# A change to a kernel

A Trainium2 kernel in raw Bass. Each change is traced through the code before it is run; then its result is given, and at the end why.

## The inputs

From the reference program:

~~~python
D_MODEL = 1024
BATCH = 1
SEQ = 256
DEPTH = 2
GRID_W = 64
N_HEADS = 8
KV_HEADS = 2
HEAD_DIM = 64
Q_PER_KV = N_HEADS // KV_HEADS
AXIS_DIM = HEAD_DIM // 2
ROPE_THETA = 10000.0
Q_BLOCK = 128
Q_DIM = N_HEADS * HEAD_DIM
KV_DIM = KV_HEADS * HEAD_DIM
CONV_CH = D_MODEL // 2
CONV_WIDTH = 31
IN_PROJ_DIM = Q_DIM + 2 * KV_DIM + 2 * CONV_CH
MIX_DIM = Q_DIM + CONV_CH
POOL_WINDOWS = (2, 4, 8, 16)
POOL_GROUPS = len(POOL_WINDOWS)
POOL_GC = D_MODEL // POOL_GROUPS
FFN_DIM = 2816
N_EXPERTS = 8
TOP_K = 2
EXPERT_DIM = 3584
PLE_DIM = 256
EPS = 1e-6
kernel_name = "hybrid_attn_conv_pool_moe_encoder"
_drawn_inputs = setup_inputs
def setup_inputs(seed: int = 0) -> dict:
    key = jax.random.key(seed)
    ks = iter(jax.random.split(key, 40))
    n_even = (DEPTH + 1) // 2
    n_odd = DEPTH // 2
    f32 = jnp.float32
    def nrm(shape, scale):
        return jax.random.normal(next(ks), shape, f32) * scale
    def gain(shape):
        return 1.0 + 0.05 * jax.random.normal(next(ks), shape, f32)
    return {
        "x": nrm((BATCH, SEQ, D_MODEL), 1.0),
        "p": nrm((DEPTH, BATCH, SEQ, PLE_DIM), 1.0),
        "norm_mix": gain((DEPTH, D_MODEL)),
        "norm_ffn": gain((DEPTH, D_MODEL)),
        "w_in": nrm((n_even, D_MODEL, IN_PROJ_DIM), D_MODEL ** -0.5),
        "q_norm": gain((n_even, HEAD_DIM)),
        "k_norm": gain((n_even, HEAD_DIM)),
        "conv_w": nrm((n_even, CONV_WIDTH, CONV_CH), CONV_WIDTH ** -0.5),
        "conv_b": nrm((n_even, CONV_CH), 0.02),
        "conv_ln_g": gain((n_even, CONV_CH)),
        "conv_ln_b": nrm((n_even, CONV_CH), 0.02),
        "w_out": nrm((n_even, MIX_DIM, D_MODEL), MIX_DIM ** -0.5),
        "ffn_wg": nrm((n_even, D_MODEL, FFN_DIM), D_MODEL ** -0.5),
        "ffn_wu": nrm((n_even, D_MODEL, FFN_DIM), D_MODEL ** -0.5),
        "ffn_wd": nrm((n_even, FFN_DIM, D_MODEL), FFN_DIM ** -0.5),
        "pool_w": nrm((n_odd, POOL_GROUPS, POOL_GC, POOL_GC), POOL_GC ** -0.5),
        "pool_scale": gain((n_odd, D_MODEL)),
        "router_w": nrm((n_odd, D_MODEL, N_EXPERTS), D_MODEL ** -0.5),
        "moe_wg": nrm((n_odd, N_EXPERTS, D_MODEL, EXPERT_DIM), D_MODEL ** -0.5),
        "moe_wu": nrm((n_odd, N_EXPERTS, D_MODEL, EXPERT_DIM), D_MODEL ** -0.5),
        "moe_wd": nrm((n_odd, N_EXPERTS, EXPERT_DIM, D_MODEL), EXPERT_DIM ** -0.5),
        "ple_norm": gain((DEPTH, D_MODEL)),
        "ple_gate_w": nrm((DEPTH, D_MODEL, D_MODEL), D_MODEL ** -0.5),
        "ple_proj": nrm((DEPTH, PLE_DIM, D_MODEL), PLE_DIM ** -0.5),
    }
def setup_inputs(seed=0):
    import zlib
    import numpy as np
    out = dict(_drawn_inputs(seed))
    spreads = {}
    factors = {'q_norm': 5.538, 'k_norm': 8.0, 'conv_b': 2.82, 'conv_ln_b': 3.522, 'ple_norm': 2.721}
    for name, (base, spread) in spreads.items():
        noise = np.random.default_rng([zlib.crc32(name.encode()), seed]).standard_normal(out[name].shape)
        drawn = base * np.exp(spread * noise) if base else spread * noise
        out[name] = __import__('jax').numpy.asarray(drawn.astype(out[name].dtype))
    for name, factor in factors.items():
        out[name] = (out[name] * factor).astype(out[name].dtype)
    return out
~~~

## The kernel

This version passes the check below. Parts that the changes do not touch are left out, as marked.

~~~python
import concourse.bass as bass
import numpy as np
from concourse import mybir
F32 = mybir.dt.float32
F32R = mybir.dt.float32r
I32 = mybir.dt.int32
U32 = mybir.dt.uint32
ALU = mybir.AluOpType
ACT = mybir.ActivationFunctionType
AX = mybir.AxisListType
P = 128
D = 1024
SEQ = 256
T = SEQ // P
KT = D // P
GRID_W = 64
HEADS, KV_HEADS, HEAD_DIM = 8, 2, 64
HALF = HEAD_DIM // 2
QK = (HEADS + KV_HEADS) * HEAD_DIM
CONV_CH, CONV_W = 512, 31
# ... lines 21 to 28 left out
ROWS = 4
PIECE = 1024
CHUNK = 4 * PIECE
RING = 7
AHEAD = 4
# ... lines 34 to 37 left out
C_IDENT, C_IOTA, C_MEAN, C_ONES, C_BEFORE, C_COS, C_SIN, C_TOKEN, C_ROW, C_END = 0, 128, 256, 384, 512, 640, 704, 768, 770, 778
# ... lines 39 to 61 left out
        if j >= 1:
            out.append(("moe_wd", j - 1))
    return out
# ... lines 65 to 70 stand in the diff
PE_TAPS = tuple((3, k) for k in range(CONV_W)) + tuple((2, k) for k in range(SHARED, CONV_W))
EARLY_TAPS = tuple((c, k) for k in range(EARLY_ROWS) for c in range(2))
LATE_PAIRS = tuple((c, k) for k in range(EARLY_ROWS, CONV_W) for c in range(2))
LATE_TAPS = sorted([((n + 0.5) / len(LATE_PAIRS), t) for n, t in enumerate(LATE_PAIRS)]
# ... lines 75 to 82 left out
ND, NX = len(DENSE), len(EXPERT)
GROUPS = EF // COLS
XP = 4 * NX
# ... lines 86 to 99 left out
    before = [m for m in range(n) if slot_of(m) == slot_of(n)]
    return FIRST[before[-1] + 1] if before else None
XSLOT = [slot_of(ND + i) for i in range(NX)]
XFILL = [sum(dmas_of(m) for m in range(1, ND) if slot_of(m) == XSLOT[i]) + 1 + sum(XSLOT[q] == XSLOT[i] for q in range(i))
         for i in range(NX)]
# ... lines 105 to 110 stand in the diff
def last_chunk(q):
    return max(i for i in range(NL) if LPIECE[i] <= q)
def kernel_program(nc, a, out):
    def sb(name, shape, dt=F32):
        return nc.alloc_sbuf_tensor(name, shape, dt)
    def sem(name):
        return nc.alloc_semaphore(name)
    ring = sb("ring", [P, RING, CHUNK])
    hi_ring = sb("hi_ring", [P, AHEAD, PIECE], F32R)
    lo_ring = sb("lo_ring", [P, AHEAD, PIECE], F32R)
    xT_hi = sb("xT_hi", [P, KT, SEQ], F32R)
    xT_lo = sb("xT_lo", [P, KT, SEQ], F32R)
    mT_hi = sb("mT_hi", [P, KT, SEQ], F32R)
    mT_lo = sb("mT_lo", [P, KT, SEQ], F32R)
    h = sb("h", [P, T, D])
    tok = sb("tok", [P, T, D])
    misc = sb("misc", [P, 2048])
    spread = sb("spread", [P, SEQ], F32R)
# ... lines 129 to 152 left out
    ident = cst[:, C_IDENT:C_IOTA]
# ... lines 154 to 198 left out
    pT_hi, pT_lo = p_views(mT_hi), p_views(mT_lo)
# ... lines 200 to 209 left out
    y_hi = [xT_hi[:, 4 * c:4 * c + 4, P:SEQ] for c in range(2)]
    y_lo = [xT_lo[:, 4 * c:4 * c + 4, P:SEQ] for c in range(2)]
    x_rows = nc.dram_tensor("x_rows", (SEQ, D), F32, kind="Internal").ap()
    y_rows = nc.dram_tensor("y_rows", (BLOCKS * P, D), F32, kind="Internal").ap()
    Y = nc.alloc_psum_tensor("Y", [P, 4, 512], F32)
    G = nc.alloc_psum_tensor("G", [P, 4, 512], F32)
    G8 = G[:, :, :].rearrange("p b (k n) -> p (b k) n", k=2)
    Y8 = Y[:, :, :].rearrange("p b (k n) -> p (b k) n", k=2)
    p_bank = [G8[:, 2:4, :], G8[:, 6:8, :]]
    xg_hi, xg_lo = xT_hi[:, :, 0:P], xT_lo[:, :, 0:P]
    xg_bank = (G[:, 3, :], Y[:, 2, :])
    aT_hi = mT_hi[:, :, 0:P].rearrange("p (b f) n -> p b f n", b=2)
    aT_lo = mT_lo[:, :, 0:P].rearrange("p (b f) n -> p b f n", b=2)
    slot_in = [sem(f"slot_in{i}") for i in range(RING)]
    hi_done, lo_done, pe_piece = sem("hi_done"), sem("lo_done"), sem("pe_piece")
    cst_in, vec_in, qk_gain_in = sem("cst_in"), sem("vec_in"), sem("qk_gain_in")
    first_in = [sem(f"first_in{s}") for s in range(4)]
# ... lines 227 to 233 stand in the diff
    qkv_copied, qk_ss, qk_std, qk_rot = sem("qkv_copied"), sem("qk_ss"), sem("qk_std"), sem("qk_rot")
    qk_tr, qk_tr_copied = sem("qk_tr"), sem("qk_tr_copied")
    sig_done, glu_done, pads_set = sem("sig_done"), sem("glu_done"), sem("pads_set")
# ... lines 237 to 246 left out
    ptok_tr, p_hi, p_lo, sig_gate, gated = sem("ptok_tr"), sem("p_hi"), sem("p_lo"), sem("sig_gate"), sem("gated")
    gate_add, half_sq, bias_set, band_scaled = sem("gate_add"), sem("half_sq"), sem("bias_set"), sem("band_scaled")
    pool_scaled, pooled = sem("pool_scaled"), sem("pooled")
    bank_done = sem("bank_done")
# ... lines 251 to 261 left out
    y_out, rows_made, pair_add = sem("y_out"), sem("rows_made"), sem("pair_add")
# ... lines 263 to 265 left out
    last_hi, last_lo, last_piece = sem("last_hi"), sem("last_lo"), sem("last_piece")
# ... lines 267 to 269 left out
    yhi_done, ylo_done, scat_mm = sem("yhi_done"), sem("ylo_done"), sem("scat_mm")
    chain_v = sem("chain_v")
    stored = sem("stored")
    w_in = a["w_in"][0].rearrange("(k p) n -> p k n", p=P)
    def dense_source(name, kind, j, pieces):
        if name == "w_in":
            c0, n = {"q": (0, 512), "kv": (512, 256)}[kind]
# ... lines 277 to 284 left out
        rows = m[j * ROWS * P:(j * ROWS + pieces) * P, :]
# ... lines 286 to 296 left out
    def _(sp):
        def load(n_slot, src, rows, width):
            dst = ring[:, n_slot, 0:rows * width].rearrange("p (r n) -> p r n", r=rows)
# ... lines 300 to 302 left out
        def load_ab(n, first, last, done):
            dst = ring[:, slot_of(n), :].rearrange("p (k h n) -> p k h n", k=KT, h=2)
            for half in range(2):
                at = 768 + half * CONV_CH + DENSE[n][2] * 256
# ... lines 307 to 321 left out
        def expert_loads(first, last, base):
            with sp.Fori(first, last) as it:
                for i, (name, j) in enumerate(EXPERT):
                    before = PB + 4 * (i - RING + 1) if i >= RING else FIRST[ND - RING + i + 1]
                    sp.wait_ge(lo_done, it * XP + before)
# ... lines 327 to 337 left out
        def last_load(i):
            src, rows, width = last_source(i)
            dst = ring[:, LSLOT[i], 0:rows * width].rearrange("p (r n) -> p r n", r=rows)
            sp.dma_start(dst, src).then_inc(last_in[LSLOT[i]] if i else slot_in[LSLOT[i]], 16)
        def last_head(done):
            for i in range(RING + 1):
                sp.wait_ge(lo_done, PB + done * XP + 4 * (i - RING + 1))
                last_load(i)
        expert_loads(0, MAIN, 0)
        sp.wait_ge(tabs_done, 1)
        n_most = sp.value_load(most[0:1, 0:1])
        with sp.If(n_most > P):
            expert_loads(MAIN, ITERS, MAIN)
            last_head(ITERS)
        with sp.Else():
            last_head(MAIN)
        for i in range(RING + 1, NL):
# ... lines 355 to 364 stand in the diff
        act.dma_start(vec[:, :], a["vectors"]).then_inc(vec_in, 16)
        def hi(n, chunk_sem=None, value=None, where=None):
            if chunk_sem is not None:
                act.wait_ge(chunk_sem, value)
            act.activation(hi_ring[:, n % AHEAD, :], where, ACT.Copy).then_inc(hi_done, 1)
        did = [0]
        def hi_upto(last):
            while did[0] <= min(last, PB - 1):
                n = did[0]
                c = max(m for m in range(ND) if FIRST[m] <= n)
                s = slot_of(c)
                if n >= AHEAD:
                    act.wait_ge(pe_piece, n - AHEAD + 1)
                if n >= PB - 2:
                    act.wait_ge(pool_scaled, 2 + 3 * (n - PB + 2))
                off = (n - FIRST[c]) * PIECE
                filled, value = (slot_in[s], 16 * fills_of(c)) if c else (first_in[n], 32)
                hi(n, filled, value, ring[:, s, off:off + PIECE])
                did[0] += 1
            for q in range(max(did[0] - PB, 0), last - PB + 1):
                act.wait_ge(pe_piece, PB + q - AHEAD + 1)
                hi(PB + q, slot_in[XSLOT[0]], 16 * XFILL[0], ring[:, XSLOT[0], q * PIECE:(q + 1) * PIECE])
                did[0] += 1
        def norm(i):
            act.activation(std[:, i, 0:1], eps[:, 0:1], ACT.Sqrt).then_inc(warm, 1)
            act.wait_ge(warm, i + 1)
            for t in range(T):
                act.wait_ge(h_ready, T * i + t + 1) if i else act.wait_ge(x_in[t], 16)
                act.activation(tok[:, t, :], h[:, t, :], ACT.Square, accum_out=ss[:, i, t:t + 1]).then_inc(ss_done, 1)
                act.wait_ge(ss_done, T * i + t + 1)
                act.activation(std[:, i, t:t + 1], ss[:, i, t:t + 1], ACT.Sqrt, bias=eps[:, 0:1], scale=1.0 / D).then_inc(std_done, 1)
        def norm_hi(i, bank=G8):
            for k in range(KT):
                act.wait_ge(tr_done, KT * i + (k | 1) + 1)
                act.activation(xT_hi[:, k, :], bank[:, k, :], ACT.Copy, scale=gains[:, i, k:k + 1]).then_inc(nhi_done, 1)
# ... lines 400 to 435 left out
        for u in range(2):
            half = slice(u * HEAD_DIM, (u + 1) * HEAD_DIM)
# ... lines 438 to 443 left out
        for i in range(HEADS + 2):
# ... lines 445 to 462 left out
            if i >= 3 and i % 2 == 1:
                c = (i - 3) // 2
                act.wait_ge(o_done, c + 1)
                act.activation(mT_hi[:, c, :], G[:, c % 2, 0:SEQ], ACT.Copy).then_inc(o_hi, 1)
        act.wait_ge(conv_mm, 1)
        act.activation(conv[:, 3, :], G[:, 3, 0:SEQ], ACT.Identity, bias=conv_b[:, 3:4]).then_inc(conv_out, 1)
        act.wait_ge(cent_done, 1)
        act.activation(ln_sq, conv, ACT.Square).then_inc(sq_done, 1)
        hi_upto(14 + AHEAD)
        act.wait_ge(var_mm, 1)
        act.activation(ln_std, G[:, 1, 0:SEQ], ACT.Sqrt, bias=eps[:, 0:1]).then_inc(lnstd_done, 1)
        act.wait_ge(lnn_done, 1)
        for c in range(CT + 1):
            if c < CT:
                act.activation(ln_out[:, c, :], conv[:, c, :], ACT.Silu, bias=ln_b[:, c:c + 1], scale=ln_g[:, c:c + 1]).then_inc(silu_c, 1)
            if c:
# ... lines 479 to 486 stand in the diff
        act.activation(factor_row, Y[:, 0, 0:SEQ], ACT.Copy).then_inc(factor_out, 1)
        def p_high(i):
            act.wait_ge(ptok_tr, i + 1)
            act.activation(pT_hi[i], p_bank[i].rearrange("p k (t n) -> p k t n", t=T), ACT.Copy).then_inc(p_hi, 1)
# ... lines 491 to 495 left out
        for n in range(6, ND):
# ... lines 497 to 507 left out
            if name == "ffn_wu":
                act.wait_ge(fmul, j + 1)
                b = 4 * (j % 2)
                act.activation(mT_hi[:, b:b + f, :], ffn_act[:, 0:f, :], ACT.Copy).then_inc(fhi, 1)
        def gate(gate_end):
            act.activation(unused[:, 0:1], eps[:, 0:1], ACT.Sigmoid)
            act.wait_ge(rstd_done, T * 3)
            for b in range(2 * T):
                t, c = b // 2, slice((b % 2) * 512, (b % 2 + 1) * 512)
                if b < 2 * T - 1:
                    act.wait_ge(bank_done, 3 * 2 + b + 1)
                else:
                    act.wait_ge(pe_piece, gate_end)
                act.activation(tok[:, t, c], Y[:, b, :], ACT.Sigmoid, scale=rstd[:, 2, t:t + 1]).then_inc(sig_gate, 1)
                if b == 2 * T - 1:
                    act.activation(std[:, 3, 0:1], eps[:, 0:1], ACT.Sqrt).then_inc(warm, 1)
                    act.wait_ge(warm, 4)
                    act.wait_ge(bias_set, 1)
                    act.activation(std[:, 3, 0:1], ss_half[:, 0, 1:2], ACT.Sqrt, bias=half_bias[:, 0:1], scale=1.0 / D).then_inc(std_done, 1)
                act.wait_ge(gate_add, b + 1)
                act.activation(tok[:, t, c], h[:, t, c], ACT.Square, accum_out=ss_half[:, t, b % 2:b % 2 + 1]).then_inc(half_sq, 1)
            act.wait_ge(half_sq, 2 * T)
            act.wait_ge(bias_set, 2)
            act.activation(std[:, 3, 1:2], ss_half[:, 1, 1:2], ACT.Sqrt, bias=half_bias[:, 1:2], scale=1.0 / D).then_inc(std_done, 1)
            act.sem_inc(ss_done, T)
        g0 = [n for n in range(ND) if DENSE[n][0] == "proj0"][0]
        norm_hi(2, Y8)
        for g, c0, c1, at in pool_scale:
# ... lines 536 to 589 left out
        def last(q):
# ... lines 591 to 596 left out
        def last_expert(done):
            for q in range(XP):
# ... lines 599 to 608 left out
                if name == "moe_wg" and s == 3:
# ... lines 610 to 613 left out
                    act.activation(x_act, G[:, 0, :], ACT.Silu).then_inc(last_silu, 1)
                if name == "moe_wu" and s == 3 and j == 3:
                    act.wait_ge(sp_mm, 1)
                    act.activation(spread[:, :], Y[:, 3, 0:SEQ], ACT.Copy).then_inc(sp_out, 1)
# ... lines 618 to 624 left out
            for q in range(XP + AHEAD + 1, LPIECE[NL]):
                last(q)
# ... lines 627 to 631 left out
        with act.Else():
            for half in range(2):
                gathered_hi(half, 2 * NE + 1 + half)
            experts(MAIN, ITERS, 1)
# ... lines 636 to 647 stand in the diff
        chain = [0]
        def link(ins):
            chain[0] += 1
            ins.then_inc(chain_v, 1)
            dve.wait_ge(chain_v, chain[0])
        def lo(n, where):
            dve.tensor_tensor(lo_ring[:, n % AHEAD, :], where, hi_ring[:, n % AHEAD, :].bitcast(F32),
                              ALU.subtract).then_inc(lo_done, 1)
        did = [0]
        def lo_upto(last):
# ... lines 658 to 670 left out
        def norm(i):
            for t in range(T):
                factor(i, t)
                dve.wait_ge(rstd_done, T * i + t + 1)
                dve.tensor_scalar(tok[:, t, :], h[:, t, :], rstd[:, i, t:t + 1], None, ALU.mult).then_inc(tok_done, 1)
        def norm_lo(i, bank=G8, first=0, last=KT):
            for k in range(first, last):
# ... lines 678 to 688 stand in the diff
        dve.sem_inc(h_ready, T)
        lo_upto(1)
        norm_lo(0, Y8)
        lo_upto(2 + AHEAD)
        def glu(half):
            c = slice(2 * half, 2 * half + 2)
            dve.wait_ge(sig_done, half + 1)
            dve.tensor_tensor(upad[:, c, PAD:PAD + SEQ], G8[:, c, :], sig_b, ALU.mult).then_inc(glu_done, 1)
            dve.wait_ge(glu_done, half + 1)
        def tap(c, k):
            if k == 0:
                dve.tensor_scalar(conv[:, c, :], upad[:, c, 0:SEQ], conv_w[:, c, 0:1], conv_b[:, c:c + 1],
                                  ALU.mult, ALU.add).then_inc(conv_v[c], 1)
            else:
                dve.wait_ge(conv_v[c], k)
                dve.scalar_tensor_tensor(out=conv[:, c, :], in0=upad[:, c, k:k + SEQ], scalar=conv_w[:, c, k:k + 1],
                                         in1=conv[:, c, :], op0=ALU.mult, op1=ALU.add).then_inc(conv_v[c], 1)
# ... lines 706 to 758 left out
        def o_low(c):
            dve.wait_ge(o_hi, c + 1)
            dve.tensor_tensor(mT_lo[:, c, :], G[:, c % 2, 0:SEQ], mT_hi[:, c, :].bitcast(F32), ALU.subtract).then_inc(o_lo, 1)
        nqk = qk_scale[:, 20:40].rearrange("p (t n) -> p n t", t=T)
        for i in range(HEADS + 2):
            if i < HEADS:
# ... lines 765 to 767 left out
                dve.tensor_tensor(s_small[:, 44 + 2 * b:46 + 2 * b], s_small[:, 40 + 2 * b:42 + 2 * b], nqk[:, i, :],
                                  ALU.mult).then_inc(neg_done, 1)
# ... lines 770 to 782 left out
        dve.tensor_tensor(conv[:, 2, :], conv[:, 2, :], G[:, 2, 0:SEQ], ALU.add).then_inc(conv_v[2], 1)
        dve.wait_ge(mean_mm, 1)
        dve.tensor_tensor(conv, conv, G[:, 0, 0:SEQ].unsqueeze(1).broadcast_to([P, CT, SEQ]), ALU.subtract).then_inc(cent_done, 1)
        lo_upto(14 + AHEAD)
        dve.wait_ge(lnstd_done, 1)
        link(dve.reciprocal(ln_rstd, ln_std))
        dve.tensor_tensor(conv, conv, ln_rstd.unsqueeze(1).broadcast_to([P, CT, SEQ]), ALU.mult).then_inc(lnn_done, 1)
        for c in range(CT):
            dve.wait_ge(c_hi, c + 1)
# ... lines 792 to 798 stand in the diff
            factor(1, t)
        dve.wait_ge(rstd_done, T * 2)
        for t in range(T):
            dve.tensor_scalar(factor_diag[:, t, :], ident, rstd[:, 1, t:t + 1], None, ALU.mult).then_inc(factor_d, 1)
        def p_low(i):
            dve.wait_ge(p_hi, i + 1)
            dve.tensor_tensor(pT_lo[i], p_bank[i].rearrange("p k (t n) -> p k t n", t=T), pT_hi[i].bitcast(F32),
                              ALU.subtract).then_inc(p_lo, 1)
        last_group = max(c[2] for c in DENSE if c[0] == "ffn_wg")
        for n in range(6, ND):
# ... lines 809 to 817 left out
            if name == "ffn_wg":
# ... lines 819 to 821 left out
                dve.wait_ge(pe_piece, FIRST[n + 1])
                dve.tensor_tensor(ffn_act[:, 0:pieces, :], G8[:, 0:pieces, :],
                                  factor_row.unsqueeze(1).broadcast_to([P, pieces, SEQ]), ALU.mult).then_inc(fscaled, 1)
            if name == "ffn_wu":
                b = 4 * (j % 2)
                dve.wait_ge(pe_piece, FIRST[n + 1])
                dve.wait_ge(fsilu, j + 1)
                dve.tensor_tensor(ffn_act[:, 0:pieces, :], ffn_act[:, 0:pieces, :], G8[:, 4:4 + pieces, :], ALU.mult).then_inc(fmul, 1)
                dve.wait_ge(fhi, j + 1)
                dve.tensor_tensor(mT_lo[:, b:b + pieces, :], ffn_act[:, 0:pieces, :], mT_hi[:, b:b + pieces, :].bitcast(F32),
                                  ALU.subtract).then_inc(flo, 1)
        g0 = [n for n in range(ND) if DENSE[n][0] == "proj0"][0]
        for t in range(T):
            dve.wait_ge(bank_done, 3 * 1 + 2) if t == 0 else dve.wait_ge(pe_piece, FIRST[g0])
# ... lines 836 to 849 stand in the diff
        norm_lo(2, Y8)
        lo_upto(FIRST[g0 + 1] - 1 + AHEAD)
# ... lines 852 to 855 left out
        for s in range(2):
            lo_upto(FIRST[g0 + 3] - 3 + s)
            for g, c0, c1, scale in pool_scale:
                if g // 2 == s:
# ... lines 860 to 866 stand in the diff
        for t in range(T):
            factor(3, t)
            dve.wait_ge(rstd_done, T * 3 + t + 1)
            dve.tensor_scalar(bands[:, t, :, :], bands[:, t, :, :], rstd[:, 3, t:t + 1], None, ALU.mult).then_inc(band_scaled, 1)
        lo_upto(PB - 2)
        norm_lo(3, G8, 0, KT // 2)
        lo_upto(PB - 1)
        norm_lo(3, G8, KT // 2, KT)
        dve.wait_ge(rw_hi_done, 1)
        dve.tensor_tensor(rw_lo[:, :, :], rw, rw_hi[:, :, :].bitcast(F32), ALU.subtract).then_inc(rw_lo_done, 1)
        for s in range(2):
            c = slice(s * 512, (s + 1) * 512)
            dve.wait_ge(pe_piece, PB - 1 + s)
            for t in range(T):
                dve.tensor_tensor(h[:, t, c], h[:, t, c], Y[:, 2 * t + s, :], ALU.add).then_inc(h_ready if s else pooled, 1)
# ... lines 882 to 896 left out
        last_gate = rt[:, 141:143]
# ... lines 898 to 931 left out
        link(dve.scalar_tensor_tensor(out=rank1, in0=ranks, scalar=-NOWHERE, in1=mask, op0=ALU.add, op1=ALU.mult))
# ... lines 933 to 989 left out
        def last(q):
# ... lines 991 to 999 left out
        def add_pair(c, t):
            dve.wait_ge(pair_in[t], 16 * (c + 1))
            if c:
                dve.wait_ge(pair_add, t + 1)
            dve.scalar_tensor_tensor(out=h[:, t, :], in0=tok[:, t, :], scalar=(p1, p2)[c][:, t:t + 1], in1=h[:, t, :],
                                     op0=ALU.mult, op1=ALU.add).then_inc(pair_add, 1)
        def last_expert():
            for q in range(XP):
# ... lines 1008 to 1015 left out
                if name == "moe_wu" and s == 3:
                    dve.wait_ge(last_piece, q + 1)
                    dve.wait_ge(last_silu, j + 1)
                    dve.tensor_tensor(x_act, x_act, G[:, 1, :], ALU.mult).then_inc(last_mul, 1)
                last(q + AHEAD)
                if name == "moe_wg" and s == 3 and j >= 1:
                    last_at_low(j - 1)
                if name == "moe_wu" and s == 0 and j == 1:
                    picks(slice(MAIN, NE), last_pick)
                if name == "moe_wd" and s == 0 and j == GROUPS - 2:
                    last_at_low(GROUPS - 1)
# ... lines 1027 to 1039 stand in the diff
                        factor(5, t)
                last(q)
        dve.wait_ge(tabs_done, 1)
# ... lines 1043 to 1046 left out
        with dve.Else():
            picks(slice(NE, NE + 1), pick_done)
            token_list(NE)
            for half in range(2):
# ... lines 1051 to 1057 stand in the diff
        pool.memset(upad[:, :, PAD + SEQ:], 0.0).then_inc(pads_set, 1)
        pool.memset(kT[:, :, :, :], 0.0).then_inc(k_zero, 1)
        pool.wait_ge(cst_in, 16)
        pool.wait_ge(qk_gain_in, 16)
        gain = qk_gain.rearrange("p (n c f) -> p n c f", c=2, f=HALF)
        for n in range(2):
            for m, (angle, c) in enumerate(((cos, 0), (sin, 1), (cos, 1), (sin, 0))):
                pool.tensor_tensor(table[:, :, n, m, :], angle[:, :, :],
                                   gain[:, n, c, :].unsqueeze(1).broadcast_to([P, T, HALF]), ALU.mult).then_inc(table_set, 1)
        pool.wait_ge(tabs_done, 1)
        pool.wait_ge(gain_in, 16)
        pool.wait_ge(h_ready, T * 5)
        pool.wait_ge(pooled, T)
        for t in range(T):
            pool.tensor_scalar(tok[:, t, :], h[:, t, :], rstd[:, 4, t:t + 1], None, ALU.mult).then_inc(row_scaled, 1)
        for t in range(T):
            pool.wait_ge(row_scaled, t + 1)
            pool.tensor_tensor(tok[:, t, :], tok[:, t, :], gain_row, ALU.mult).then_inc(x_scaled, 1)
        for t in range(T):
            pool.wait_ge(x_scaled, t + 1)
            pool.dma_start(x_rows[t * P:(t + 1) * P, :], tok[:, t, :]).then_inc(x_rows_in, 16)
# ... lines 1079 to 1119 left out
        def pairs(blocks):
            pool.wait_ge(y_rows_in, 16 * (blocks + 1))
            pool.wait_ge(rows_made, 1)
            for c in range(2):
                for t in range(T):
                    if c:
                        pool.wait_ge(pair_add, t + 1)
# ... lines 1127 to 1141 left out
    def _(pe):
        def piece(n, last):
            last.then_inc(pe_piece, 1)
        def three(dst, s_hi, s_lo, m_hi, m_lo, start, stop):
            pe.matmul(dst, s_hi, m_hi, start=start, stop=False, skip_group_check=True)
            pe.matmul(dst, s_lo, m_hi, start=False, stop=False, skip_group_check=True)
            return pe.matmul(dst, s_hi, m_lo, start=False, stop=stop, skip_group_check=True)
# ... lines 1149 to 1168 stand in the diff
                pe.wait_ge(lo_done, n0 + s + 1)
                w_hi, w_lo = piece_at(hi_ring, n0 + s, width), piece_at(lo_ring, n0 + s, width)
                for r in range(per):
                    k = s * per + r
                    for t in range(T):
                        ins = three(dst(t), xT_hi[:, k, t * P:(t + 1) * P], xT_lo[:, k, t * P:(t + 1) * P],
                                    w_hi[:, r, :], w_lo[:, r, :], k == 0, k == KT - 1)
                piece(n0 + s, ins)
            return ins
        def cols_channels(n0, pieces, bank0, width, i):
            per = PIECE // width
            tiles = width // P
            for s in range(pieces):
                pe.wait_ge(lo_done, n0 + s + 1)
                w_hi, w_lo = piece_at(hi_ring, n0 + s, width), piece_at(lo_ring, n0 + s, width)
                for r in range(per):
                    k = s * per + r
                    if bank0 == 0:
                        pe.wait_ge(nlo_done, KT * i + k + 1)
                    for f in range(tiles):
                        ins = three(G8[:, 2 * bank0 + f, :], w_hi[:, r, f * P:(f + 1) * P], w_lo[:, r, f * P:(f + 1) * P],
# ... lines 1190 to 1202 stand in the diff
            return ins
        def bank_rows(n, tiles):
            for b in range(2 * T):
                t, c = b // 2, b % 2
                for u, (s_hi, s_lo) in enumerate(tiles):
                    if b == 0:
                        pe.wait_ge(lo_done, n + u + 1)
                    w_hi, w_lo = hi_ring[:, (n + u) % AHEAD, :], lo_ring[:, (n + u) % AHEAD, :]
                    ins = three(Y[:, b, :], s_hi[:, t * P:(t + 1) * P], s_lo[:, t * P:(t + 1) * P],
                                w_hi[:, c * 512:(c + 1) * 512], w_lo[:, c * 512:(c + 1) * 512], False, u == len(tiles) - 1)
                    if b == 2 * T - 1:
# ... lines 1214 to 1219 stand in the diff
            for t in range(T):
                for u, (s_hi, s_lo) in enumerate(tiles):
                    w_hi, w_lo = hi_ring[:, (n + u) % AHEAD, :], lo_ring[:, (n + u) % AHEAD, :]
                    for c in range(2):
                        ins = three(bank[:, 2 * t + c, :], s_hi[:, t * P:(t + 1) * P], s_lo[:, t * P:(t + 1) * P],
                                    w_hi[:, c * 512:(c + 1) * 512], w_lo[:, c * 512:(c + 1) * 512], False, u == 1)
                        if u and (t, c) != (T - 1, 1):
                            ins.then_inc(bank_done, 1)
                    if t == T - 1:
                        piece(n + u, ins)
        pe.wait_ge(cst_in, 16)
        norm(0, Y8)
        def ab_channels(n0, half, pieces):
            for s in pieces:
                pe.wait_ge(lo_done, n0 + s + 1)
                w_hi, w_lo = piece_at(hi_ring, n0 + s, 512), piece_at(lo_ring, n0 + s, 512)
                for r in range(2):
                    k = 2 * s + r
                    if half == 0:
                        pe.wait_ge(nlo_done, k + 1)
# ... lines 1240 to 1274 left out
        for i in range(STEPS):
# ... lines 1276 to 1289 left out
            if i >= 2:
# ... lines 1291 to 1295 left out
                for k in range(T):
                    ins = pe.matmul(G[lo_p:lo_p + HEAD_DIM, (hd // 2) % 2, 0:SEQ],
# ... lines 1298 to 1304 left out
        pe.wait_ge(conv_v[2], SHARED + 1)
        pe.wait_ge(conv_out, 1)
# ... lines 1307 to 1324 stand in the diff
                for t in range(T):
                    ins = pe.transpose(p_bank[i][:, k, t * P:(t + 1) * P], p_tok[i][t][:, k * P:(k + 1) * P], ident)
            ins.then_inc(ptok_tr, 1)
        last_group = max(c[2] for c in DENSE if c[0] == "ffn_wg")
        norm(1, Y8)
        for n in range(6, ND):
# ... lines 1331 to 1344 left out
            if name == "ffn_wd":
# ... lines 1346 to 1350 left out
                if j == last_group:
                    b = 4 * (j % 2)
                    last_rows(FIRST[n], [(mT_hi[:, b + f, :], mT_lo[:, b + f, :]) for f in range(2)], Y)
                    continue
                for f in range(pieces):
                    b = 4 * (j % 2) + f
                    rows(FIRST[n] + f, mT_hi[:, b, :], mT_lo[:, b, :], Y, j == 0 and f == 0, False)
        def ple(first):
            pe.wait_ge(p_lo, 2)
# ... lines 1360 to 1368 stand in the diff
        unread(Y[:, 0, :], 10)
        for t in range(T):
            pe.wait_ge(band_scaled, t + 1)
            for k in range(KT):
                ins = pe.matmul(G8[:, k, t * (SEQ - BAND):t * (SEQ - BAND) + BAND], h[:, t, k * P:(k + 1) * P], bands[:, t, k // 2, :],
                                start=(t == 0 and k % 2 == 0), stop=(t == T - 1), skip_group_check=True)
                if t == T - 1:
                    ins.then_inc(tr_done, 1)
        for s in range(2):
            n = FIRST[ND - 1] + s
            pe.wait_ge(lo_done, n + 1)
            w_hi, w_lo = piece_at(hi_ring, n, 256), piece_at(lo_ring, n, 256)
            for r in range(4):
                g, k = 2 * s + r // 2, 4 * s + r
                pe.wait_ge(nlo_done, KT * 3 + k + 1)
# ... lines 1384 to 1389 left out
        pe.wait_ge(h_ready, T * 5)
        for k in range(KT):
            pe.wait_ge(nlo_done, KT * 4 + k + 1)
# ... lines 1393 to 1424 left out
        def up_piece(bank, slot, s):
            w_hi, w_lo = piece_at(hi_ring, slot, 512), piece_at(lo_ring, slot, 512)
# ... lines 1427 to 1441 left out
        def experts(first, last, extra):
            with pe.Fori(first, last) as it:
# ... lines 1444 to 1448 left out
                for i, (name, j) in enumerate(EXPERT):
                    if name == "moe_wd":
                        for f in range(4):
# ... lines 1452 to 1456 left out
                            pe.wait_ge(lo_done, it * XP + (n + 1))
# ... lines 1458 to 1461 left out
                    bank, free = (0, xsilu) if name == "moe_wg" else (1, xmul)
                    if j:
                        pe.wait_ge(free, it * GROUPS + j)
                    for s in range(4):
                        n = PB + 4 * i + s
                        pe.wait_ge(lo_done, it * XP + (n + 1))
# ... lines 1468 to 1476 left out
        def last_head(done, gathered):
            for s in range(4):
                pe.wait_ge(lo_done, PB + done * XP + s + 1)
                if s % 2 == 0:
                    pe.wait_ge(xlo_done, 2 * gathered - 1 + s // 2)
                up_piece(0, PB + s, s).then_inc(last_piece, 1)
        def last_transposes(j):
            pe.wait_ge(last_mul, j + 1)
# ... lines 1485 to 1498 stand in the diff
                    continue
                bank, free = (0, last_silu) if name == "moe_wg" else (1, last_mul)
                if name != "moe_wd" and j:
                    pe.wait_ge(free, j)
                for s in range(4):
# ... lines 1504 to 1508 left out
                    if q >= AHEAD:
                        pe.wait_ge(last_lo, q - AHEAD + 1)
                    ins = down_piece(q, j, s) if name == "moe_wd" else up_piece(bank, q, s)
                    ins.then_inc(last_piece, 1)
# ... lines 1513 to 1516 left out
                elif name == "moe_wu" and j == 2:
                    pe.wait_ge(last_pick, 1)
                    for t in range(T):
                        ins = pe.transpose(Y[:, 3, t * P:(t + 1) * P], pick[:, t, :], ident)
                    ins.then_inc(sp_mm, 1)
# ... lines 1522 to 1552 stand in the diff
            last_head(MAIN, MAIN + 1)
            last_expert(MAIN)
        with pe.Else():
# ... lines 1556 to 1614 left out
~~~

## The check

Each version is built for the chip and then run in the instruction-level simulator with its race detector on. The run must end, and the outputs must be finite and agree with the reference within bounds. A version can fail by a data race, a semaphore race, a deadlock, NaN or inf, wrong values, a read of memory that it has not written, or a refusal by the build. The simulator fills memory that was never written with NaN and refuses most reads of bytes that still belong to an earlier tile.

## Change 1, to the kernel above

~~~diff
--- before.py
+++ after.py
@@ -65,6 +65,7 @@
 DENSE = dense_chunks()
 EXPERT = expert_chunks()
 RAW = (1, 2, 4, 5)
+HALVED = (1, 5)
 SCALED = (0, 3)
 SHARED = 26
 EARLY_ROWS = 16
@@ -105,6 +106,7 @@
 PER = NX // RING
 LAST = [(name, j, 4) for name, j in EXPERT] + [("proj1", 0, 2), ("gate1", 0, 4), ("gate1", 1, 4)]
 NL = len(LAST)
+LAST_PARTS = ((0, 0, 512), (1, 0, 512), (2, 0, 512), (3, 0, 256), (3, 256, 512))
 LPIECE = [sum(c[2] for c in LAST[:i]) for i in range(NL + 1)]
 LSLOT = [XSLOT[i % NX] for i in range(NL)]
 LFILL = [sum(LSLOT[q] == LSLOT[i] for q in range(1, i + 1)) for i in range(NL)]
@@ -227,7 +229,7 @@
     p_in, band_in, scale_in = sem("p_in"), sem("band_in"), sem("scale_in")
     x_in = [sem(f"x_in{t}") for t in range(T)]
     eps_set = sem("eps_set")
-    h_ready = sem("h_ready")
+    h_ready, half_ready = sem("h_ready"), sem("half_ready")
     warm = sem("warm")
     ss_done, std_done, rstd_done, tok_done = sem("ss_done"), sem("std_done"), sem("rstd_done"), sem("tok_done")
     tr_done, nhi_done, nlo_done = sem("tr_done"), sem("nhi_done"), sem("nlo_done")
@@ -355,10 +357,10 @@
             sp.wait_ge(last_lo, 4 * (i - RING + 1) - AHEAD)
             last_load(i)
         out_rows = out[0].rearrange("(t p) d -> p t d", p=P)
-        for t, c0, c1, n in ((0, 0, D, 2), (1, 0, 512, 3), (1, 512, D, 4)):
+        for t, c0, c1, n in ((0, 0, D, 2), (1, 0, 512, 3), (1, 512, 768, 4), (1, 768, D, 5)):
             sp.wait_ge(gated, n)
             sp.dma_start(out_rows[:, t, c0:c1], h[:, t, c0:c1]).then_inc(stored, 16)
-        sp.wait_ge(stored, 16 * 3)
+        sp.wait_ge(stored, 16 * 4)
     @block.scalar
     def _(act):
         act.dma_start(cst[:, :], a["consts"]).then_inc(cst_in, 16)
@@ -479,8 +481,9 @@
                 act.wait_ge(silu_c, c)
                 act.activation(mT_hi[:, 3 + c, :], ln_out[:, c - 1, :], ACT.Copy).then_inc(c_hi, 1)
                 hi_upto(13 + c + AHEAD)
+        hi_upto(20 + AHEAD)
+        norm_hi(1, Y8)
         hi_upto(21 + AHEAD)
-        norm_hi(1, Y8)
         norm(1)
         hi_upto(FIRST[7] - 1 + AHEAD)
         act.wait_ge(factor_mm, 1)
@@ -636,12 +639,12 @@
             last_expert(ITERS)
         act.activation(unused[:, 1:2], eps[:, 0:1], ACT.Sigmoid)
         act.wait_ge(rstd_done, T * 6)
-        for b in range(2 * T):
+        for n, (b, c0, c1) in enumerate(LAST_PARTS):
             if b < 2 * T - 1:
                 act.wait_ge(bank_done, 3 * 3 + b + 1)
             else:
                 act.wait_ge(last_piece, LPIECE[NL])
-            act.activation(tok[:, b // 2, (b % 2) * 512:(b % 2 + 1) * 512], Y[:, b, :], ACT.Sigmoid,
+            act.activation(tok[:, b // 2, (b % 2) * 512 + c0:(b % 2) * 512 + c1], Y[:, b, c0:c1], ACT.Sigmoid,
                            scale=rstd[:, 5, b // 2:b // 2 + 1]).then_inc(sig_gate, 1)
     @block.vector
     def _(dve):
@@ -678,11 +681,13 @@
                 dve.wait_ge(nhi_done, KT * i + (k | 1) + 1)
                 dve.scalar_tensor_tensor(out=xT_lo[:, k, :], in0=bank[:, k, :], scalar=gains[:, i, k:k + 1],
                                          in1=xT_hi[:, k, :].bitcast(F32), op0=ALU.mult, op1=ALU.subtract).then_inc(nlo_done, 1)
-        def add_rows(i, use, end):
-            for t in range(T):
-                dve.wait_ge(bank_done, 3 * use + 2) if t == 0 else dve.wait_ge(pe_piece, end)
-                dve.tensor_tensor(h[:, t, :], h[:, t, :], Y[:, 2 * t:2 * t + 2, :].rearrange("p b n -> p (b n)"),
-                                  ALU.add).then_inc(h_ready, 1)
+        def add_halves(i, use, end):
+            for c in range(2):
+                for t in range(T):
+                    b = 2 * c + t
+                    dve.wait_ge(bank_done, 3 * use + b + 1) if b < 3 else dve.wait_ge(pe_piece, end)
+                    dve.tensor_tensor(h[:, t, c * 512:(c + 1) * 512], h[:, t, c * 512:(c + 1) * 512], Y[:, b, :],
+                                      ALU.add).then_inc(h_ready if c else half_ready, 1)
             dve.wait_ge(h_ready, T * (i + 1))
         dve.memset(eps[:, :], EPS).then_inc(eps_set, 1)
         norm(0)
@@ -792,7 +797,7 @@
             dve.tensor_tensor(mT_lo[:, 4 + c, :], ln_out[:, c, :], mT_hi[:, 4 + c, :].bitcast(F32), ALU.subtract).then_inc(c_lo, 1)
             lo_upto(14 + c + AHEAD)
         lo_upto(19 + AHEAD)
-        add_rows(1, 0, 22)
+        add_halves(1, 0, 22)
         norm_lo(1, Y8)
         lo_upto(21 + AHEAD)
         for t in range(T):
@@ -836,14 +841,13 @@
             dve.scalar_tensor_tensor(out=h[:, t, :], in0=Y[:, 2 * t:2 * t + 2, :].rearrange("p b n -> p (b n)"),
                                      scalar=rstd[:, 1, t:t + 1], in1=h[:, t, :], op0=ALU.mult, op1=ALU.add).then_inc(h_ready, 1)
         dve.wait_ge(h_ready, T * 3)
-        def gate(i):
+        def gate():
             for b in range(2 * T):
                 t, c = b // 2, slice((b % 2) * 512, (b % 2 + 1) * 512)
-                dve.wait_ge(sig_gate, 2 * T * i + b + 1)
+                dve.wait_ge(sig_gate, b + 1)
                 link(dve.tensor_tensor(tok[:, t, c], tok[:, t, c], G[:, b, :], ALU.mult))
-                ins = dve.tensor_tensor(h[:, t, c], h[:, t, c], tok[:, t, c], ALU.add)
-                ins.then_inc(gated if i else gate_add, 1)
-                if i == 0 and b % 2:
+                dve.tensor_tensor(h[:, t, c], h[:, t, c], tok[:, t, c], ALU.add).then_inc(gate_add, 1)
+                if b % 2:
                     dve.wait_ge(half_sq, b)
                     dve.tensor_scalar(half_bias[:, t:t + 1], ss_half[:, t, 0:1], 1.0 / D, EPS, ALU.mult, ALU.add).then_inc(bias_set, 1)
         lo_upto(FIRST[g0] - 1 + AHEAD)
@@ -860,7 +864,7 @@
                     at = ring[:, slot_of(ND - 1), g * 512:(g + 1) * 512].rearrange("p (k n) -> p k n", k=2)[:, :, c0:c1]
                     dve.tensor_tensor(at, at, scale.unsqueeze(1).broadcast_to([P, 2, c1 - c0]), ALU.mult).then_inc(pool_scaled, 1)
         lo_upto(FIRST[g0 + 3] - 1)
-        gate(0)
+        gate()
         dve.wait_ge(gate_add, 2 * T)
         dve.sem_inc(h_ready, T)
         dve.wait_ge(band_in, 16)
@@ -1027,13 +1031,15 @@
                 if name == "moe_wd" and s == 1 and 2 <= j < 2 + 2 * T:
                     add_pair((j - 2) // T, j % T)
             last(XP - 1 + AHEAD)
-            for t in range(T):
-                dve.wait_ge(scat_mm, t + 1)
-                dve.wait_ge(pair_add, T + t + 1)
-                dve.scalar_tensor_tensor(out=h[:, t, :], in0=Y[:, 2 * t:2 * t + 2, :].rearrange("p b n -> p (b n)"),
-                                         scalar=last_gate[:, t:t + 1], in1=h[:, t, :], op0=ALU.mult, op1=ALU.add).then_inc(h_ready, 1)
+            for c in range(2):
+                for t in range(T):
+                    part = h[:, t, c * 512:(c + 1) * 512]
+                    dve.wait_ge(scat_mm, 2 * c + t + 1)
+                    dve.wait_ge(pair_add, T + t + 1)
+                    dve.scalar_tensor_tensor(out=part, in0=Y[:, 2 * c + t, :], scalar=last_gate[:, t:t + 1], in1=part,
+                                             op0=ALU.mult, op1=ALU.add).then_inc(h_ready if c else half_ready, 1)
+            norm_lo(5, Y8)
             last(XP + AHEAD)
-            norm_lo(5, Y8)
             for q in range(XP + AHEAD + 1, LPIECE[NL]):
                 if q == XP + AHEAD + 2:
                     for t in range(T):
@@ -1051,7 +1057,11 @@
                 gathered_lo(half, 2 * NE + 1 + half)
             experts(MAIN, ITERS, 1)
             last_expert()
-        gate(1)
+        for n, (b, c0, c1) in enumerate(LAST_PARTS):
+            t, c = b // 2, slice((b % 2) * 512 + c0, (b % 2) * 512 + c1)
+            dve.wait_ge(sig_gate, 2 * T + n + 1)
+            link(dve.tensor_tensor(tok[:, t, c], tok[:, t, c], G[:, b, c0:c1], ALU.mult))
+            dve.tensor_tensor(h[:, t, c], h[:, t, c], tok[:, t, c], ALU.add).then_inc(gated, 1)
     @block.gpsimd
     def _(pool):
         pool.memset(upad[:, :, 0:PAD], 0.0)
@@ -1149,20 +1159,27 @@
         def unread(bank, count):
             for _ in range(count):
                 pe.matmul(bank, xT_hi[:, 0, 0:P], xT_hi[:, 0:2, :], start=True, stop=True)
+        def norm_half(i, bank, half):
+            src = h if i in RAW else tok
+            for t in range(T):
+                if i not in HALVED and i not in RAW:
+                    pe.wait_ge(tok_done, T * SCALED.index(i) + t + 1)
+                elif half or i not in HALVED + (4,):
+                    pe.wait_ge(h_ready, T * i + t + 1)
+                elif i == 4:
+                    pe.wait_ge(pooled, t + 1)
+                for k in range(half * KT // 2, (half + 1) * KT // 2):
+                    if i in HALVED:
+                        if half == 0 and t == 0 and k % 2 == 0:
+                            pe.wait_ge(half_ready, T * HALVED.index(i) + k // 2 + 1)
+                        if half and t == 0 and k == KT - 2:
+                            pe.wait_ge(h_ready, T * (i + 1))
+                    ins = pe.transpose(bank[:, k, t * P:(t + 1) * P], src[:, t, k * P:(k + 1) * P], ident)
+                    if t == T - 1:
+                        ins.then_inc(tr_done, 1)
         def norm(i, bank=G8):
-            src = h if i in RAW else tok
             for half in range(2):
-                for t in range(T):
-                    if i == 4 and half == 0:
-                        pe.wait_ge(pooled, t + 1)
-                    elif i in RAW:
-                        pe.wait_ge(h_ready, T * i + t + 1)
-                    else:
-                        pe.wait_ge(tok_done, T * SCALED.index(i) + t + 1)
-                    for k in range(half * KT // 2, (half + 1) * KT // 2):
-                        ins = pe.transpose(bank[:, k, t * P:(t + 1) * P], src[:, t, k * P:(k + 1) * P], ident)
-                        if t == T - 1:
-                            ins.then_inc(tr_done, 1)
+                norm_half(i, bank, half)
         def cols_tokens(n0, pieces, dst, width):
             per = PIECE // width
             for s in range(pieces):
@@ -1190,13 +1207,15 @@
                                     xT_hi[:, k, :], xT_lo[:, k, :], k == 0 and f % 2 == 0, k == KT - 1)
                 piece(n0 + s, ins)
             return ins
-        def rows(n, s_hi, s_lo, bank, first, last):
+        def rows(n, s_hi, s_lo, bank, first, last, freed=None):
             pe.wait_ge(lo_done, n + 1)
             w_hi, w_lo = hi_ring[:, n % AHEAD, :], lo_ring[:, n % AHEAD, :]
             if len(s_hi.shape) == 2:
                 s_hi, s_lo = (s.rearrange("p (t n) -> p t n", t=T) for s in (s_hi, s_lo))
             for t in range(T):
                 for c in range(2):
+                    if freed is not None:
+                        pe.wait_ge(nlo_done, freed + 2 * (2 * t + c + 1))
                     ins = three(bank[:, 2 * t + c, :], s_hi[:, t, :], s_lo[:, t, :],
                                 w_hi[:, c * 512:(c + 1) * 512], w_lo[:, c * 512:(c + 1) * 512], first, last)
             piece(n, ins)
@@ -1214,6 +1233,27 @@
                         piece(n + u, ins)
                 if b < 2 * T - 1:
                     ins.then_inc(bank_done, 1)
+        def out_rows(n, e, first):
+            pe.wait_ge(lo_done, n + 1)
+            w_hi, w_lo = hi_ring[:, n % AHEAD, :], lo_ring[:, n % AHEAD, :]
+            for c in range(2):
+                for t in range(T):
+                    ins = three(Y[:, 2 * c + t, :], mT_hi[:, e, t * P:(t + 1) * P], mT_lo[:, e, t * P:(t + 1) * P],
+                                w_hi[:, c * 512:(c + 1) * 512], w_lo[:, c * 512:(c + 1) * 512], first, False)
+            piece(n, ins)
+        def last_out_rows(n, e):
+            for u in range(2):
+                pe.wait_ge(lo_done, n + u + 1)
+            for c in range(2):
+                for t in range(T):
+                    for u in range(2):
+                        w_hi, w_lo = hi_ring[:, (n + u) % AHEAD, :], lo_ring[:, (n + u) % AHEAD, :]
+                        ins = three(Y[:, 2 * c + t, :], mT_hi[:, e + u, t * P:(t + 1) * P], mT_lo[:, e + u, t * P:(t + 1) * P],
+                                    w_hi[:, c * 512:(c + 1) * 512], w_lo[:, c * 512:(c + 1) * 512], False, u == 1)
+                        if (c, t) == (1, T - 1):
+                            piece(n + u, ins)
+                    if (c, t) != (1, T - 1):
+                        ins.then_inc(bank_done, 1)
         def last_rows(n, tiles, bank):
             for u in range(2):
                 pe.wait_ge(lo_done, n + u + 1)
@@ -1307,18 +1347,18 @@
         for c in range(CT):
             ins = pe.matmul(G[:, 0, 0:SEQ], mean_mat, conv[:, c, :], start=(c == 0), stop=(c == CT - 1))
         ins.then_inc(mean_mm, 1)
-        rows(14, mT_hi[:, 0, :], mT_lo[:, 0, :], Y, True, False)
+        out_rows(14, 0, True)
         pe.wait_ge(sq_done, 1)
         for c in range(CT):
             ins = pe.matmul(G[:, 1, 0:SEQ], mean_mat, ln_sq[:, c, :], start=(c == 0), stop=(c == CT - 1))
         ins.then_inc(var_mm, 1)
         for e in range(1, 4):
-            rows(14 + e, mT_hi[:, e, :], mT_lo[:, e, :], Y, False, False)
+            out_rows(14 + e, e, False)
         for e in range(4, 6):
             pe.wait_ge(c_lo, e - 3)
-            rows(14 + e, mT_hi[:, e, :], mT_lo[:, e, :], Y, False, False)
+            out_rows(14 + e, e, False)
         pe.wait_ge(c_lo, 4)
-        last_rows(20, [(mT_hi[:, e, :], mT_lo[:, e, :]) for e in (6, 7)], Y)
+        last_out_rows(20, 6)
         def p_transposes(i):
             pe.wait_ge(p_in, 16 * 2 * T)
             for k in range(2):
@@ -1360,9 +1400,8 @@
             rows(first, pT_hi[0][:, 0], pT_lo[0][:, 0], G, True, False)
             norm(2, Y8)
             rows(first + 1, pT_hi[0][:, 1], pT_lo[0][:, 1], G, False, True)
-            pe.wait_ge(nlo_done, KT * 3)
             for k in range(KT - 4):
-                rows(first + 2 + k, xT_hi[:, k, :], xT_lo[:, k, :], Y, k == 0, False)
+                rows(first + 2 + k, xT_hi[:, k, :], xT_lo[:, k, :], Y, k == 0, False, None if k else KT * 2)
             bank_rows(first + KT - 2, [(xT_hi[:, k, :], xT_lo[:, k, :]) for k in range(KT - 4, KT)])
         ple(FIRST[[n for n in range(ND) if DENSE[n][0] == "proj0"][0]])
         pe.wait_ge(sig_gate, 2)
@@ -1485,14 +1524,17 @@
             if j:
                 pe.wait_ge(last_at_lo, j)
             act_transposes().then_inc(last_at_mm, 1)
-        def last_rows_of(q, s_hi, s_lo, bank, first, last):
+        def last_rows_of(q, s_hi, s_lo, bank, first, last, tokens=range(T), freed=None):
             pe.wait_ge(last_lo, q - AHEAD + 1)
             w_hi, w_lo = hi_ring[:, q % AHEAD, :], lo_ring[:, q % AHEAD, :]
-            for t in range(T):
+            for t in tokens:
                 for c in range(2):
+                    if freed is not None:
+                        pe.wait_ge(nlo_done, freed + 2 * (2 * t + c + 1))
                     ins = three(bank[:, 2 * t + c, :], s_hi[:, t, :], s_lo[:, t, :],
                                 w_hi[:, c * 512:(c + 1) * 512], w_lo[:, c * 512:(c + 1) * 512], first, last)
-            ins.then_inc(last_piece, 1)
+                if t == T - 1:
+                    ins.then_inc(last_piece, 1)
         def last_expert(done):
             for i, (name, j) in enumerate(EXPERT):
                 if i == 0:
@@ -1522,31 +1564,29 @@
             last_rows_of(XP, pT_hi[1][:, 0], pT_lo[1][:, 0], G, True, False)
             pe.wait_ge(sp_out, 1)
             pe.wait_ge(ylo_done, 2)
+            for c in range(2):
+                for t in range(T):
+                    dst = Y[:, 2 * c + t, :]
+                    pe.matmul(dst, spread[:, t * P:(t + 1) * P], y_hi[c], start=True, stop=False)
+                    pe.matmul(dst, spread[:, t * P:(t + 1) * P], y_lo[c], start=False, stop=True).then_inc(scat_mm, 1)
             for t in range(T):
-                for c in range(2):
-                    dst = Y[:, 2 * t + c, :]
-                    pe.matmul(dst, spread[:, t * P:(t + 1) * P], y_hi[c], start=True, stop=False)
-                    ins = pe.matmul(dst, spread[:, t * P:(t + 1) * P], y_lo[c], start=False, stop=True)
-                ins.then_inc(scat_mm, 1)
-            norm(5, Y8)
-            last_rows_of(XP + 1, pT_hi[1][:, 1], pT_lo[1][:, 1], G, False, True)
-            pe.wait_ge(nlo_done, KT * 6)
-            for k in range(KT - 2):
+                norm_half(5, Y8, t)
+                last_rows_of(XP + 1, pT_hi[1][:, 1], pT_lo[1][:, 1], G, False, True, (t,))
+            for k in range(KT - 3):
                 last_rows_of(XP + 2 + k, xT_hi[:, k, :].rearrange("p (t n) -> p t n", t=T),
-                             xT_lo[:, k, :].rearrange("p (t n) -> p t n", t=T), Y, k == 0, False)
-            for u in range(2):
-                pe.wait_ge(last_lo, XP + KT + u - AHEAD + 1)
-            for t in range(T):
-                for u in range(2):
-                    q, k = XP + KT + u, KT - 2 + u
-                    w_hi, w_lo = hi_ring[:, q % AHEAD, :], lo_ring[:, q % AHEAD, :]
-                    for c in range(2):
-                        ins = three(Y[:, 2 * t + c, :], xT_hi[:, k, t * P:(t + 1) * P], xT_lo[:, k, t * P:(t + 1) * P],
-                                    w_hi[:, c * 512:(c + 1) * 512], w_lo[:, c * 512:(c + 1) * 512], False, u == 1)
-                        if u and (t, c) != (T - 1, 1):
-                            ins.then_inc(bank_done, 1)
-                    if t == T - 1:
+                             xT_lo[:, k, :].rearrange("p (t n) -> p t n", t=T), Y, k == 0, False, freed=None if k else KT * 5)
+            for u in range(3):
+                pe.wait_ge(last_lo, XP + KT - 1 + u - AHEAD + 1)
+            for b in range(2 * T):
+                t, c = b // 2, slice((b % 2) * 512, (b % 2 + 1) * 512)
+                for u in range(3):
+                    q, k = XP + KT - 1 + u, KT - 3 + u
+                    ins = three(Y[:, b, :], xT_hi[:, k, t * P:(t + 1) * P], xT_lo[:, k, t * P:(t + 1) * P],
+                                hi_ring[:, q % AHEAD, c], lo_ring[:, q % AHEAD, c], False, u == 2)
+                    if b == 2 * T - 1:
                         ins.then_inc(last_piece, 1)
+                if b < 2 * T - 1:
+                    ins.then_inc(bank_done, 1)
         n_most = pe.value_load(most[0:1, 0:1])
         experts(0, MAIN, 0)
         with pe.If(n_most <= P):
~~~

### Trace

**Step 1. Hunks, in order.**
- `HALVED = (1, 5)` and `LAST_PARTS` (five parts, bank 3 cut at column 256) are added.
- `half_ready` is a new semaphore beside `h_ready`.
- SP: four stores, `gated` thresholds 2, 3, 4, 5, and `stored` waits for 64.
- ACT: `hi_upto(20 + AHEAD)`, then `norm_hi(1, Y8)`, then `hi_upto(21 + AHEAD)`.
- ACT tail: the sigmoid runs over `LAST_PARTS` and increments `sig_gate` five times.
- DVE: `add_rows` becomes `add_halves`, with Y bank `2 * c + t`.
- DVE: `gate` loses its argument, and the tail is written out over `LAST_PARTS`.
- DVE `last_expert`: the add is split by halves, and `norm_lo(5, Y8)` goes ahead of `last(XP + AHEAD)`.
- PE: `norm_half`, `out_rows` and `last_out_rows` are new; `freed` and `tokens` arguments are added; the `nlo_done` waits for `KT * 3` and `KT * 6` go; scatter order is (c, t); the last three gate pieces are grouped by bank.

**Step 2. Output projection layout.** `out_rows` writes `Y[:, 2 * c + t, :]` from token block t and weight columns `c * 512`. `add_halves` adds `Y[:, b, :]`, b = 2c + t, into `h[:, t, c * 512:...]`. For c=0, t=1 both sides use bank 1; for c=1, t=0 both use bank 2. Piece 14 passes `first` True, so each bank gets one start; later pieces pass False. Banks are still first written in the order 0, 1, 2, 3, so earlier waits on Y meet the same sequence.

**Step 3. Signals of that projection.** `last_out_rows(20, 6)` increments `bank_done` after banks 0, 1, 2, giving 1, 2, 3. DVE waits `3 * 0 + b + 1`, the same numbers. At (1, 1), u=0 raises `pe_piece` to 21 and u=1 to 22; DVE waits 22 for bank 3. Each wait covers a finished bank, so no bank is shared by the two engines.

**Step 4. `norm_half` for i=1.** Do the transposes overwrite a bank still being added? Y8 index k lies in bank k // 2.
- half 0, t=0: k=0 waits `half_ready` 1 (bank 0 and `h[:, 0, 0:512]` done); k=2 waits 2 (bank 1 and `h[:, 1, 0:512]`). t=1 needs only what 2 already gave.
- half 1, t=0: `h_ready` T+1 = 3 covers bank 2 and `h[:, 0, 512:]`; k=6 waits `h_ready` 4 for bank 3.

The earlier `dve.sem_inc(h_ready, T)` supplies the first 2, and the adds with c=1 supply 3 and 4. For i=0 and 3 the function keeps `tok_done`; i=2 waits `h_ready` in both halves; i=4 waits `pooled`, then `h_ready`. Those are the old rules.

**Step 5. ACT reading `h` in `norm(1)`.** Its wait is `h_ready` 3, while the first half was signalled on `half_ready`. ACT has already run `norm_hi(1, Y8)`, whose `tr_done` comes from transposes behind PE's waits for `half_ready` 2 and `h_ready` 4. That chain covers both halves of both blocks.

**Step 6. Moved `hi_upto`.** Piece 24 needs `pe_piece` 21, met inside `last_out_rows`. `norm_hi(1)` needs transposes, which need the adds; DVE reaches them after `lo_upto(23)`, which does not depend on piece 24. PE's next pieces after the norm start at 22, already within `lo_upto(23)`. No cycle forms.

**Step 7. `ple` without its full wait.** k=0 passes `freed` = 16. Bank b waits `nlo_done` 16 + 2(b+1): 18, 20, 22, 24. At 18, k=0 and 1 have been read from bank 0 by ACT and then DVE, and `xT_hi[:, 0]`, `xT_lo[:, 0]` are written. Bank 3 waits 24, the removed threshold, before any k≥1 row. So the operands of later rows are complete too.

**Step 8. Scatter and final add.** PE writes bank 2c+t and raises `scat_mm` to 1, 2, 3, 4; DVE waits `2 * c + t + 1`. `pair_add` is awaited at 3 and 4 for the two blocks. `half_ready` stood at 2 and rises to 4; `h_ready` goes from 10 to 12. In `norm_half(5, ...)` the waits are 3 at k=0, 4 at k=2, then `h_ready` 11 and 12. Only one branch runs `last_expert`, so counts are not doubled.
Could `norm_hi(5)` overwrite `y_hi`, a view of `xT_hi`? It needs `tr_done` from transposes that PE issues after all scatter matmuls; the tensor engine page of the Trainium skill says matmuls start and complete in program order. The overwrite is therefore later.

**Step 9. Interleaved projection piece.** t=0: half 0 transposes, then piece XP+1 into G banks 0, 1 without a `last_piece` increment. t=1: half 1, then G banks 2, 3 and one increment. Its `last_lo` threshold XP-2 is met by `last(XP + 1)` on DVE. DVE's `norm_lo(5)` needs transposes and `norm_hi` only; PE needs piece XP+4 no earlier than k=2. ACT's conversion of XP+4 needs piece XP, which PE finishes before the scatter. ACT's exact order there is left out, but XP+1 does not wait on `nlo_done` either, so the printed dependencies close no cycle.

**Step 10. Gate pieces.** k=0 waits 42, 44, 46, 48 for its four banks. Rows use q = XP+2 to XP+6 for k=0..4; the group uses q = XP+7, 8, 9 for k=5, 6, 7. LAST ends with 2+4+4 pieces, so XP+9 is the last. Three held slots out of four: converting XP+9 needs piece XP+5 released, and PE has issued through XP+6. At b=3 three increments bring `last_piece` to `LPIECE[NL]`; the first three banks bring `bank_done` to 10, 11, 12, matching ACT's `3 * 3 + b + 1`.

**Step 11. Tail.** `sig_gate` stands at 4 and reaches 9; DVE waits 5 to 9. Parts (3, 0, 256) and (3, 256, 512) map to h columns 512:768 and 768:1024. `gated` 2 covers block 0, 3 the next half, then 4 and 5 the quarters. ACT reads Y and DVE reads G, disjoint banks; each DVE instruction has at most one PSUM tensor input. `link` orders the product before the add. Four stores give 64.

**Step 12. Remaining names.** The printed call of `add_rows` and both printed calls of `gate` are changed. `last_rows` survives for ffn. Operand slices have 512 or fewer output columns inside one bank. No SBUF or PSUM allocation is added.

**Step 13. Weighing.** No fault was found. The riskiest new access is the first gate row overwriting Y bank 0 while `norm_lo` still reads later banks; `pe.wait_ge(nlo_done, freed + 2 * (2 * t + c + 1))` closes it bank by bank. Some risk remains in the left-out ACT lines. The forecast is that the version passes.

Verdict before the run: it passes the check (chance of passing: 91 in 100).

### Result

The version passed the check. It also gave the right result on a Trainium2 chip.

## Why change 1 passed

A near version failed with a data race:

~~~text
PsumBankConflict: PSUM bank conflict (core 0): Activation READ(Y) and the earlier PE WRITE(Y) both use PSUM bank 3, partitions 0-31, and nothing orders them: the earlier instruction is PE instruction #6619 and engine Activation is only synchronized with PE instructions through #6610.
Prior Instruction I-9118 :  PE Matmult out=[dt.float32@Y_set+1792:[[2048, 128], [1, 256]]] in=[dt.float32r@lo_ring_set+1792:[[4096, 128], [1, 256]], dt.float32r@xT_hi_set+1920:[[2048, 128], [1, 128]]] start_tensor_calc=False stop_tensor_calc=True tile_size=(128, 128) tile_position=(0, 0)  update:S[last_piece]++1
[cut]
~~~

From that version to this one:

~~~diff
--- before.py
+++ after.py
@@ -641,6 +641,6 @@
         act.wait_ge(rstd_done, T * 6)
         for n, (b, c0, c1) in enumerate(LAST_PARTS):
-            if n < len(LAST_PARTS) - 1:
-                act.wait_ge(bank_done, 3 * 3 + n + 1)
+            if b < 2 * T - 1:
+                act.wait_ge(bank_done, 3 * 3 + b + 1)
             else:
                 act.wait_ge(last_piece, LPIECE[NL])
@@ -1578,14 +1578,13 @@
             for u in range(3):
                 pe.wait_ge(last_lo, XP + KT - 1 + u - AHEAD + 1)
-            for b, c0, c1 in LAST_PARTS:
-                t, at = b // 2, (b % 2) * 512
+            for b in range(2 * T):
+                t, c = b // 2, slice((b % 2) * 512, (b % 2 + 1) * 512)
                 for u in range(3):
                     q, k = XP + KT - 1 + u, KT - 3 + u
-                    w_hi, w_lo = hi_ring[:, q % AHEAD, at + c0:at + c1], lo_ring[:, q % AHEAD, at + c0:at + c1]
-                    ins = three(Y[:, b, c0:c1], xT_hi[:, k, t * P:(t + 1) * P], xT_lo[:, k, t * P:(t + 1) * P],
-                                w_hi, w_lo, False, u == 2)
-                    if (b, c1) == (2 * T - 1, 512):
+                    ins = three(Y[:, b, :], xT_hi[:, k, t * P:(t + 1) * P], xT_lo[:, k, t * P:(t + 1) * P],
+                                hi_ring[:, q % AHEAD, c], lo_ring[:, q % AHEAD, c], False, u == 2)
+                    if b == 2 * T - 1:
                         ins.then_inc(last_piece, 1)
-                if (b, c1) != (2 * T - 1, 512):
+                if b < 2 * T - 1:
                     ins.then_inc(bank_done, 1)
         n_most = pe.value_load(most[0:1, 0:1])
~~~

The easiest place to break is the split of Y bank 3. `LAST_PARTS` cuts the sigmoid's reads at column 256, but a PSUM bank cannot be shared by columns: the PSUM page says TensorE and ScalarE on one bank and quadrant collide even at disjoint columns.

The near version split PE's writes too. It raised `bank_done` after columns 0:256, and `if n < len(LAST_PARTS) - 1` let ACT read `Y[:, 3, 0:256]` on that count while PE still wrote columns 256:512. The message agrees. `Y_set+1792` is 3 * 512 + 256, the second half of bank 3. ACT was synchronized only through #6610, nine instructions before #6619, and the second part is three pieces of three matmuls. The message does not print the read's columns; 0:256 is likely.

Here PE fills each bank whole with `for b in range(2 * T)`. `if b < 2 * T - 1` keeps both bank 3 parts off `bank_done`, so both wait for `last_piece` at `LPIECE[NL]`. That count is reached only by the third increment at b = 3, on PE's last write to Y. Only ACT's reads, DVE's work and the stores are split. DVE takes its other factor from G, whose writes PE has finished by then.

The trace in hindsight. The forecast was right. Step 10 decided the tail: the three increments at b=3 reach `LPIECE[NL]`. Together with the two parts of bank 3 in step 11, that orders both reads after every write to the bank. The trace never asked whether a column split inside one bank is safe, and step 13 named Y bank 0 under `norm_lo` as riskiest, where the near run points to bank 3. Steps 2 to 4, 7 and 8 close the other bank hand-overs with correct counts. Step 9 rests partly on left-out ACT lines; the pass settles that doubt about a cycle.

To carry over. When a read of a matmul's PSUM output is split by columns within one bank, check that every part is ordered against all of PE's writes to that bank and quadrant, not just those to its own columns.
